# A change to a kernel

A Trainium2 kernel in Tile. Each change is traced through the code before it is run; then its result is given, and at the end why.

## The inputs

From the reference program:

~~~python
D_MODEL = 1024
BATCH = 1
SEQ = 256
DEPTH = 2
N_A_LAYERS = DEPTH // 2
N_B_LAYERS = DEPTH - N_A_LAYERS
MLSTM_HEADS = 4
MLSTM_INNER = 2 * D_MODEL
MLSTM_HEAD_DIM = MLSTM_INNER // MLSTM_HEADS
CONV_WIDTH = 4
MLSTM_CHUNK = 128
ATTN_HEADS = 16
ATTN_HEAD_DIM = D_MODEL // ATTN_HEADS
MOBA_BLOCK = 256
MOBA_TOPK = 3
MOBA_QCHUNK = 32
N_EXPERTS = 16
N_GROUPS = 4
EXPERTS_PER_GROUP = N_EXPERTS // N_GROUPS
MOE_TOPK = 2
D_FF_EXPERT = 512
MOE_ROW_BLOCK = 256
DEEPNORM_ALPHA = (2.0 * DEPTH) ** 0.25
DEEPNORM_BETA = (8.0 * DEPTH) ** -0.25
LN_EPS = 1e-5
N_MOD_PER_LAYER = 6
kernel_name = 'hybrid_mlstm_moba_groupmoe'
~~~

The reference program's inputs, by name, type and shape:

~~~text
x: float32 [1, 256, 1024]
c: float32 [1, 1024]
w_ada: float32 [1024, 14336]
b_ada: float32 [14336]
ln_g: float32 [2, 2, 1024]
ln_b: float32 [2, 2, 1024]
a_w_in: float32 [1, 1024, 4096]
a_conv_w: float32 [1, 4, 2048]
a_conv_b: float32 [1, 2048]
a_wq: float32 [1, 4, 512, 512]
a_wk: float32 [1, 4, 512, 512]
a_wv: float32 [1, 4, 512, 512]
a_w_if: float32 [1, 2048, 8]
a_b_if: float32 [1, 8]
a_gn_g: float32 [1, 2048]
a_skip: float32 [1, 2048]
a_w_out: float32 [1, 2048, 1024]
b_w_kv: float32 [1024, 2048]
b_wq: float32 [1, 1024, 1024]
b_wo: float32 [1, 1024, 1024]
moe_w_router: float32 [1024, 16]
moe_b_router: float32 [16]
moe_w_gate: float32 [2, 16, 1024, 512]
moe_w_up: float32 [2, 16, 1024, 512]
moe_w_down: float32 [2, 16, 512, 1024]
~~~

## The kernel

This version passes the check below. Parts that the changes do not touch are left out, as marked.

~~~python
from collections import deque
from contextlib import ExitStack
import numpy as np
import concourse.bass as bass
import concourse.tile as tile
from concourse import mybir
F32 = mybir.dt.float32
F32R = mybir.dt.float32r
BF16 = mybir.dt.bfloat16
I32 = mybir.dt.int32
AF = mybir.ActivationFunctionType
OP = mybir.AluOpType
AX = mybir.AxisListType
PSUM = bass.MemoryType.PSUM
P = 128
D = 1024
S = 256
NT = S // P
KD = D // P
DI = 2048
KI = DI // P
NH = 4
DH = DI // NH
AH = 16
E = 16
NG = 4
SLOTS = 64
ALPHA = (2.0 * 2) ** 0.25
EPS = 1e-5
RING = 10
RING2 = 11
EXTRA = 4
RATE = (0.9, 1.3, 0.9)
ON_PE = (2, 4, 12, 6)
WA = 3
WB = 3
AHEAD = 100
FIRST = 300
QZ = 3
LO_TAGS = ("yh", "yl", "aT", "shared")
SMALL = 1
LATE = 2
WARM = 5, 4
PIN = True
S0 = 1
GROUPS = 3
START = dict(p=(1, "P"), P=(0, "P"), v=(1, "V"), V=(0, "V"))
LOW = (), (2,), (2,), (2,)
SEQ = "dddvVd1xsd0dss", "dddvVd1xsd0dss", "dddvVd1xsd0dss"
FILL = 8, 4, 14
LEAD = 1, 4
PE_ORDER = 1, 0, 4, 3, 2
LAST = (0, 256), (256, 256), (512, 256), (768, 256)
PAST = 4
AT = 2, 6
BACC = dict(dynamic_dma_scratch_size=1024)
BIG = 1e30
def _columns(groups):
    at, span, o = {}, [], 0
    for g, names in enumerate(groups):
        o0 = o
        for n, w in names:
            at[n] = (g, o - o0, w)
            o += w
        span.append((o0, o - o0))
    return at, span, o
PC, PC_SPAN, NPC = _columns(((("c", KD), ("bada", 112), ("lng", 32), ("lnb", 32), ("wr", KD * E), ("br", E)),
                             (("cb", KI), ("gn", KI), ("skip", KI), ("cw", 4 * KI), ("wif", KI * 8), ("bif", 2))))
CS, CS_SPAN, NCS = _columns(((("ident", P), ("sel4", 1), ("iota", SLOTS), ("selr", E)),
                             (("hide", S), ("before", P), ("self", 12)), (("dist", 384),)))
def constants():
    a = np.zeros((P, NCS), np.float32)
    p = np.arange(P)[:, None]
    f = np.arange(P)[None, :]
    def put(name, v):
        g, o, w = CS[name]
        o += CS_SPAN[g][0]
        a[:, o:o + w] = v
    put("ident", np.eye(P))
    tri = np.where(p <= f, 0.0, BIG)
    put("hide", np.concatenate([tri, np.zeros((P, P))], 1))
    dd = (p - f).astype(np.float64)
    put("dist", np.concatenate([np.where(dd >= 0, dd, BIG), dd + P, np.where(dd >= 0, dd, BIG)], 1))
    put("before", (p < f))
    put("iota", np.arange(SLOTS)[None, :])
    put("sel4", p % 32 == 0)
    m = np.zeros((P, 12))
    for g in range(4):
        for j in range(4):
            m[32 * g + j, j] = 1
            m[32 * g + 4 + j, 4 + j] = 1
    put("self", m)
    m = np.zeros((P, E))
    for g in range(4):
        for j in range(E):
            m[32 * g + j, j] = 1
    put("selr", m)
    return a
class Ordered:
    pinned = False
    def __init__(self, tc, engine):
        self.tc, self.engine = tc, engine
    def __getattr__(self, name):
        f = getattr(self.engine, name)
        if not Ordered.pinned:
            return f
        def g(*a, **kw):
            return self.tc.keep_in_program_order(f(*a, **kw))
        return g
class Blocks:
    def __init__(self, parts):
        self.parts = parts
    def __getitem__(self, key):
        p, k, n = key
        size = self.parts[0].shape[1]
        i, j = (k, k + 1) if isinstance(k, int) else (k.start, k.stop)
        assert (j - 1) // size == i // size
        return self.parts[i // size][p, i % size if isinstance(k, int) else slice(i % size, (j - 1) % size + 1), n]
def body(tc, **aps):
    with ExitStack() as ctx:
        _body(ctx, tc, **aps)
def _body(ctx, tc, x, w_ada, a_w_in, a_wq, a_wk, a_wv, a_w_out, b_w_kv, b_wq, b_wo, moe_w_gate, moe_w_up,
          moe_w_down, pc, rows, cst, out):
    nc = tc.nc
    V, A, T = [Ordered(tc, e) for e in (nc.vector, nc.scalar, nc.tensor)]
    G = nc.gpsimd
    keep = ctx.enter_context(tc.tile_pool(name="keep", bufs=1))
    small = ctx.enter_context(tc.tile_pool(name="small", bufs=2))
    ring = ctx.enter_context(tc.tile_pool(name="ring", bufs=RING * 2))
    psA = ctx.enter_context(tc.tile_pool(name="psA", bufs=4, space=PSUM))
    psB = ctx.enter_context(tc.tile_pool(name="psB", bufs=4, space=PSUM))
    def bankA(name):
        return psA.tile([P, 512], F32, tag="A", name=name)
    def bankB(name):
        return psB.tile([P, 512], F32, tag="B", name=name)
    cs = {0: keep.tile([P, CS_SPAN[0][1]], F32, name="cs")}
    pk = {0: keep.tile([P, PC_SPAN[0][1]], F32, name="pk")}
    xt = keep.tile([P, NT, D], F32, name="xt")
    rw = keep.tile([P, P], F32, name="rw")
    G.memset(rw, 0.0)
    nc.sync.dma_start(pk[0][:, 0:KD], pc[:, 0:KD])
    def load_x(q):
        nc.sync.dma_start(xt[:, :, 256 * q:256 * q + 256], x[:, 256 * q:256 * q + 256].rearrange("(t p) d -> p t d", p=P))
    def C(name):
        g, o, w = CS[name]
        return cs[g][:, o:o + w]
    def K(name):
        g, o, w = PC[name]
        return pk[g][:, o:o + w]
    def load_group(pool, tiles, spans, src, g, queue=A):
        o, w = spans[g]
        tiles[g] = pool.tile([P, w], F32, name=f"group{len(tiles)}_{w}")
        queue.dma_start(tiles[g], src[:, o:o + w])
    ident = C("ident")
    more, plan = deque(), deque()
    work = []
    count = [0]
    def pieces(name, *srcs):
        count[0] += 1
        srcs = [src.rearrange("(k p) n -> p k n", p=P) for src in srcs]
        _, k, n = srcs[0].shape
        m = min(1024 // n, k)
        parts = [[] for _ in srcs]
        for i in range(k // m):
            for z, src in enumerate(srcs):
                pool = ring
                if plan and plan[0]:
                    pool = more[0]
                    more.rotate(-1)
                plan.rotate(-1)
                parts[z].append(pool.tile([P, m, n], F32, tag="w", name=f"{name}_{z}{i}"))
                nc.sync.dma_start(parts[z][i], src[:, m * i:m * i + m, :])
        return [Blocks(v) for v in parts]
    def piece(name, src):
        return pieces(name, src)[0]
    def more_rings(stack, n, name, side=None, lead=0):
        new = [stack.enter_context(tc.tile_pool(name=f"{name}{i}", bufs=1, side=side, reuse_waits="tile")) for i in range(n)]
        more.extendleft(new if side is None else new[::-1])
        make_plan(lead)
        def end():
            for p in new:
                more.remove(p)
            make_plan(0)
        stack.callback(end)
    def make_plan(lead):
        plan.clear()
        if more:
            n, m = 2 * RING + len(more) - lead, len(more)
            plan.extend([0] * lead + [(i + 1) * m // n - i * m // n for i in range(n)])
    def room(name, n):
        return [ring.tile([P, 1024], F32, tag="w", name=f"{name}{i}") for i in range(n)]
    def cols(w, j, name):
        v = [piece(f"{name}_{i}", w[512 * i:512 * i + 512, 512 * j:512 * j + 512]) for i in range(2)]
        return lambda k: v[k // 4][:, k % 4:k % 4 + 2, :]
    def split(pool, src, name, dst=None, low=None):
        if dst is None:
            dst = pool.tile([P, 2, 2, 512], F32R, tag="whl", name=name)
        with tc.high_priority(AHEAD):
            A.copy(dst[:, 0], src)
            (low or V).tensor_tensor(dst[:, 1], src, dst[:, 0].bitcast(F32), op=OP.subtract)
        return [(dst[:, 0, i, :], dst[:, 1, i, :]) for i in range(2)]
    def split_to(hi, lo, src):
        A.copy(hi, src)
        V.tensor_tensor(lo, src, hi.bitcast(F32), op=OP.subtract)
    def mm3(ps, l, r, start, stop):
        T.matmul(ps, l[0], r[0], start=start, stop=False, skip_group_check=True)
        T.matmul(ps, l[0], r[1], start=False, stop=False, skip_group_check=True)
        T.matmul(ps, l[1], r[0], start=False, stop=stop, skip_group_check=True)
    def block_cm(banks, w, act, start, stop):
        for c in range(4):
            o = banks[c // 2][:, 256 * (c % 2):256 * (c % 2) + 256]
            mm3(o, tuple(v[:, P * c:P * c + P] for v in w), act, start and c % 2 == 0, stop)
    def dense_cm(pool, w, ks, act, banks, name, part=None):
        for i in range(0, len(ks), 2):
            if part is not None and i not in part:
                continue
            pump()
            ws = split(pool, w(ks[i]), f"{name}{ks[i]}")
            for z in range(2):
                if z:
                    pump()
                block_cm(banks, ws[z], act(i + z), i + z == 0, i + z == len(ks) - 1)
    def dense_tm(pool, w, ks, act, banks, name):
        for i in range(0, len(ks), 2):
            pump()
            ws = split(pool, w(ks[i]), f"{name}{ks[i]}")
            for z in range(2):
                if z:
                    pump()
                for t in range(NT):
                    mm3(banks[t], act(i + z, t), ws[z], i + z == 0, i + z == len(ks) - 1)
    mod = keep.tile([P, 14, KD], F32, name="mod")
    coef = keep.tile([P, 8, KD], F32, name="coef")
    csil = K("c")
    epsc = keep.tile([P, 1], F32, name="epsc")
    warm = keep.tile([P, 1], F32, name="warm")
    wr = keep.tile([P, KD * E + E], F32, name="wr")
    rb = keep.tile([P, 2 * E], F32, name="rb")
    G.memset(wr, 0.0)
    ones = keep.tile([P, 1], F32, name="ones")
# ... lines 241 to 244 left out
    gaterow = {}
    before = keep.tile([P, P], BF16, name="before")
    onesq = keep.tile([P, 1], BF16, name="onesq")
    G.memset(onesq, 1.0)
    def stay_warm(n, name):
        if n:
            ps = bankB(f"warm{name}")
        for _ in range(n):
            tc.keep_in_program_order(T.matmul(ps, onesq.to_broadcast([P, P]), onesq.to_broadcast([P, 512]), start=True, stop=True))
    def shared(name):
        return keep.tile([P, 512], F32, tag="shared", name=name)
    def is_gate(j):
        return j < 12 and j % 3 == 2
    def ada_load(j, hf, i):
        return piece(f"ada{j}_{hf}_{i}", w_ada[512 * i:512 * i + 512, D * j + 512 * hf:D * j + 512 * hf + 512])
    def ada_sum(j, hf, red, accs):
# ... lines 261 to 269 left out
        if not is_gate(j):
            mr = small.tile([P, 256], F32, tag="cv", name=f"mr{j}_{hf}")
# ... lines 272 to 281 left out
    def ada_columns(j, hf, mr):
        pt = bankB(f"adat{j}_{hf}")
        q = slice(64 * hf, 64 * hf + 64)
        for b in range(2):
            T.transpose(pt[:, 64 * b:64 * b + 64], mr[q, P * b:P * b + P], ident[q, q])
        k = 4 * hf
        V.tensor_tensor(mod[:, j, k:k + 4].rearrange("p (g b) -> p b g", b=2),
                        pt[:, 0:P].rearrange("p (b g z) -> p b g z", b=2, g=2)[:, :, :, 0],
                        K("bada")[:, 8 * j + k:8 * j + k + 4].rearrange("p (g b) -> p b g", b=2), op=OP.add)
    def ada_end(j, hf, red, accs, delay):
        mr = ada_sum(j, hf, red, accs)
        for _ in range(delay):
            yield 0
        if not is_gate(j):
            ada_columns(j, hf, mr)
    def ada_steps(j, hf, nacc=1, delay=8):
        acc = [work[0].tile([P, 512], F32, tag="adacc", name=f"adacc{j}_{hf}_{i}") for i in range(nacc)]
# ... lines 299 to 309 left out
        for _ in range(delay):
            yield 0
        yield from ada_end(j, hf, ones.to_broadcast([P, 32]), acc, delay // 4)
    def ada_pe(j, hf, delay=2):
        ps = bankB(f"adapp{j}_{hf}")
        for i in range(2):
            w = ada_load(j, hf, i)
            for k in range(4):
                T.matmul(ps[32 * k:32 * k + 32, :], csil[:, 4 * i + k:4 * i + k + 1].to_broadcast([P, 32]), w[:, k, :],
                         start=(i == 0), stop=(i == 1))
        pr = work[0].tile([P, 512], F32, tag="adacc", name=f"adapr{j}_{hf}")
        A.copy(pr, ps)
        yield 8
        for _ in range(delay):
            yield 0
        yield from ada_end(j, hf, C("sel4").to_broadcast([P, 32]), [pr], delay)
    def run_all(g):
        for _ in g:
            pass
# ... lines 329 to 331 left out
    def step(g):
        try:
            return next(g)
        except StopIteration:
            return None
    def pump():
        for p in list(tail):
            if step(p[1]) is None:
                tail.remove(p)
        rate[1] = min(rate[1] + rate[0], 4.0)
        while todo and rate[1] >= 1:
            r = step(todo[0][1])
            if r:
                rate[1] -= r
            else:
                tail.append(todo.popleft())
    def ada_all(js=range(14)):
        for q in (tail, todo):
            for p in [p for p in q if p[0] in js]:
                run_all(p[1])
                q.remove(p)
    def queue(js, r):
        rate[0] = r
        todo.extend((j, (ada_pe if j in ON_PE else ada_steps)(j, hf)) for j in js for hf in range(2))
    def gate_rows(j):
        gt = keep.tile([P, D], F32, tag="gate", name=f"gate{j}")
        for h in range(2):
            pg = bankB(f"adag{j}_{h}")
            for g in range(2):
                q = 2 * h + g
                T.matmul(pg[:, 256 * g:256 * g + 256], ident[:, 32 * q:32 * q + 1].to_broadcast([P, P]), gaterow[j],
                         start=True, stop=True)
            A.activation(gt[:, 512 * h:512 * h + 512], pg, AF.Identity, bias=ones)
        return gt
    def coefs(i, ln, jsh, ks=slice(0, KD)):
        sc = coef[:, 2 * i, :]
        sh = coef[:, 2 * i + 1, :]
        V.tensor_scalar(sc[:, ks], mod[:, jsh + 1, ks], 1.0, None, op0=OP.add)
        if ln is None:
            V.tensor_copy(sh[:, ks], mod[:, jsh, ks])
        else:
            V.tensor_tensor(sh, sc, K("lnb")[:, 8 * ln:8 * ln + 8], op=OP.mult)
            V.tensor_tensor(sh, sh, mod[:, jsh, :], op=OP.add)
            V.tensor_tensor(sc, sc, K("lng")[:, 8 * ln:8 * ln + 8], op=OP.mult)
        return sc, sh
    def before_moe(layer):
# ... lines 378 to 382 left out
        t = small.tile([P, 2, KD, E], F32, tag="cv", name=f"wrt{layer}")
        for z, m in enumerate((sc, sh)):
            V.tensor_tensor(t[:, z], wk, m.unsqueeze(2).to_broadcast([P, KD, E]), op=OP.mult)
        ps = bankB(f"rb{layer}")
        T.matmul(ps[:, 0:2 * KD * E], ones.to_broadcast([P, P]), t.rearrange("p z k e -> p (z k e)"), start=True, stop=True)
        V.tensor_reduce(rb.rearrange("p (z e) -> p z e", z=2), ps[:, 0:2 * KD * E].rearrange("p (z k e) -> p z e k", z=2, k=KD),
                        axis=AX.X, op=OP.add)
        V.scalar_tensor_tensor(wr[:, 0:KD * E].rearrange("p (k e) -> p k e", e=E), rb[:, 0:E].unsqueeze(1).to_broadcast([P, KD, E]),
                               -1.0 / D, t[:, 0], op0=OP.mult, op1=OP.add)
        return gate
    def ln_rows(ln, t, scale):
        for q in range(2):
            for h in range(2):
                A.activation(t[q][:, 512 * h:512 * h + 512], ln_bank(ln, q, h, bankB), AF.Copy, scale=scale)
        return t
    def ln_bank(ln, q, h, bank):
        pg = bank(f"lnps{ln}_{q}_{h}")
        for z in range(4):
            r = 32 * q + 8 * ln + 4 * h + z
            T.matmul(pg[:, P * z:P * z + P], ident[:, r:r + 1].to_broadcast([P, P]), rw, start=True, stop=True)
        return pg
    def transposed(src, name, k2):
        pt = bankB(f"{name}{k2}")
        for kk in range(2):
            k = 2 * k2 + kk
            for t in range(NT):
                T.transpose(pt[:, 256 * kk + P * t:256 * kk + P * t + P], src[:, t, P * k:P * k + P], ident)
        return pt
    def modulated(src, emit, name):
        for k2 in range(KD // 2):
            pt = transposed(src, name, k2)
            for kk in range(2):
                emit(2 * k2 + kk, pt[:, 256 * kk:256 * kk + 256], k2 % 2)
    def affine(dst, ps, sc, sh, k, odd):
        if odd:
            V.tensor_scalar(dst, ps, sc[:, k:k + 1], sh[:, k:k + 1], op0=OP.mult, op1=OP.add)
        else:
            A.activation(dst, ps, AF.Identity, bias=sh[:, k:k + 1], scale=sc[:, k:k + 1])
    def affine_split(hi, lo, sc, sh, nm):
        def emit(k, ps, odd):
            t = small.tile([P, S], F32, tag="cv", name=f"{nm}{k}")
            affine(t, ps, sc, sh, k, odd)
            split_to(hi[:, k, :], lo[:, k, :], t)
        return emit
    def preload(func):
        ins = A.activation(warm, epsc, func)
        tc.keep_in_program_order(ins)
        return ins.ins
    def rstd_of(dst, var):
        A.activation(dst, var, AF.Sqrt, bias=epsc)
        V.reciprocal(dst, dst)
    def add_gated(t, o, n, y, gate, name, dst=xt):
        c = slice(o, o + n)
        tmp = small.tile([P, 512], F32, tag="lntmp", name=f"lntmp{name}{t}{o}")[:, 0:n]
        V.tensor_tensor(tmp, y, gate[:, c], op=OP.mult)
        V.tensor_tensor(dst[:, t, c], dst[:, t, c], tmp, op=OP.add)
    def ln_stats(src, t, name):
        st = small.tile([P, 4, 6], F32, tag="lnst", name=f"lnst{name}{t}")
        mv = small.tile([P, 2], F32, tag="lnmv", name=f"lnmv{name}{t}")
        rs = small.tile([P, 1], F32, tag="lnrs", name=f"lnrs{name}{t}")
        for i in range(4):
            V.bn_stats(st[:, i, :], src[:, t, 256 * i:256 * i + 256])
        V.bn_aggr(mv, st)
        rstd_of(rs, mv[:, 1:2])
        return mv[:, 0:1], rs
    def normalise(src, t, st, on_act=False):
        if on_act:
            nb = small.tile([P, 1], F32, tag="lnnb", name=f"lnnb{count[0]}_{t}")
            V.scalar_tensor_tensor(nb, st[0], -1.0, st[1], op0=OP.mult, op1=OP.mult)
            return A.activation(xt[:, t, :], src[:, t, :], AF.Identity, bias=nb, scale=st[1])
        return V.tensor_scalar(xt[:, t, :], src[:, t, :], st[0], st[1], op0=OP.subtract, op1=OP.mult)
    def ln_affine(row):
        for t in range(NT):
            G.tensor_tensor(xt[:, t, :], xt[:, t, :], row[0], op=OP.mult)
            G.tensor_tensor(xt[:, t, :], xt[:, t, :], row[1], op=OP.add)
    actx = ExitStack()
    wsp = actx.enter_context(tc.tile_pool(name="wsp", bufs=WA))
    work.append(actx.enter_context(tc.tile_pool(name="worka", bufs=2)))
    pa = actx.enter_context(tc.tile_pool(name="pa", bufs=1))
    pe = actx.enter_context(tc.tile_pool(name="pe", bufs=1))
    ph = pe.tile([P, KD, S], F32R, tag="hh", name="hh")
    xc, vall = {}, {}
    for n in PE_ORDER:
        if n == 4:
            pl_ = pe.tile([P, KD, S], F32R, name="hl")
        else:
            xc[n] = pe.tile([P, 4, S], F32, tag=f"xc{n}", name=f"xc{n}")
            vall[n] = pe.tile([P, NT, DH], F32, tag=f"v{n}", name=f"v{n}")
    ptx = ExitStack()
    pt1 = ptx.enter_context(tc.tile_pool(name="pt", bufs=1, side="right"))
    sT = pe.tile([P, NH, 384], F32, name="sT")
    wif = pe.tile([P, KI, 32], F32, name="wif")
    G.memset(wif, 0.0)
# ... lines 476 to 480 left out
    def start_ada_load(q):
        for m in (1, 0):
            wada[m, q] = piece(f"ada{m}_{q}", w_ada[:, D * m + 256 * q:D * m + 256 * q + 256])
            if m and q == 0:
                nc.sync.dma_start(cs[0][:, 0:P + 1], cst[:, 0:P + 1])
                load_x(0)
                nc.sync.dma_start(pk[0][:, KD:], pc[:, KD:PC_SPAN[0][1]])
            elif m:
                load_x(q)
    def start_sum(q, m, eng):
        w = wada[m, q]
        if eng == "P":
            ps = bankB(f"adas{m}_{q}")
            acc = [work[0].tile([P, 256], F32, tag="adacc", name=f"adacs{m}_{q}")]
            for k in range(KD):
                g = 32 * (k % 4)
                T.matmul(ps[g:g + 32, 0:256], csil[:, k:k + 1].to_broadcast([P, 32]), w[:, k, :],
                         start=(k < 4), stop=(k >= 4), skip_group_check=True)
                if q == 0 and k % 4 == 3:
                    stay_warm(FILL[1], f"{m}{k}")
            with tc.high_priority(FIRST):
                A.copy(acc[0], ps[:, 0:256])
        else:
            two = work[0].tile([P, 2, 256], F32, tag="adacc", name=f"adacs{m}_{q}")
            acc = [two[:, 0], two[:, 1]]
            with tc.high_priority(FIRST):
                for k in range(KD):
# ... lines 508 to 510 left out
                    else:
                        V.scalar_tensor_tensor(a, w[:, k, :], c, a, op0=OP.mult, op1=OP.add)
        sums[m, q] = acc, C("sel4") if eng == "P" else ones
    def start_mod(q, m):
        acc, red = sums[m, q]
        pt = bankB(f"adat{m}_{q}")
        with tc.high_priority(FIRST):
            for b in range(2):
                for i, a in enumerate(acc):
                    T.matmul(pt[:, b:b + 1], a[:, P * b:P * b + P], red, start=(i == 0), stop=(i == len(acc) - 1))
            k = slice(2 * q, 2 * q + 2)
            if m:
                V.scalar_tensor_tensor(sc[:, k], pt[:, 0:2], 1.0, K("bada")[:, KD + 2 * q:KD + 2 * q + 2], op0=OP.add, op1=OP.add)
            else:
                V.tensor_tensor(sh[:, k], pt[:, 0:2], K("bada")[:, k], op=OP.add)
    def start_x(q):
        x_ = small.tile([P, 2, S], F32, tag="lntmp", name=f"xT0_{q}")
        A.copy(x_, transposed(xt, "tx", q).rearrange("p (k s) -> p k s", k=2))
        return x_
    def start_emit(q, x_):
        with tc.high_priority(FIRST):
            t = [small.tile([P, S], F32, tag="cv", name=f"aff0_{q}_{kk}") for kk in range(2)]
            for kk in range(2):
                k = 2 * q + kk
                affine(ph[:, k, :], x_[:, kk, :], sc, sh, k, 0)
                affine(t[kk], x_[:, kk, :], sc, sh, k, 1)
            for kk in range(2):
                k = 2 * q + kk
                V.tensor_tensor(pl_[:, k, :], t[kk], ph[:, k, :].bitcast(F32), op=OP.subtract)
    def start_split(q):
        h = sum(z == q for z, _ in halves)
        halves[q, h] = split(wsp, win[h, 2 * q], f"win{h}_{2 * q}", low=G if h in LOW[q] else None)
    def start_loads(q):
        for h in range(3):
            win[h, 2 * q] = piece(f"win{h}_{q}", a_w_in[256 * q:256 * q + 256, 512 * h:512 * h + 512])[:, 0:2, :]
        if q == GROUPS:
            load_group(pa, pk, PC_SPAN, pc, 1, nc.sync)
            G.tensor_copy(wif[:, :, 0:8], K("wif").rearrange("p (k j) -> p k j", j=8))
            nc.sync.dma_start(cs[0][:, P + 1:], cst[:, P + 1:CS_SPAN[0][1]])
            load_group(pa, cs, CS_SPAN, cst, 1, nc.sync)
            nc.sync.dma_start(rw[0:96, :], rows)
            G.tensor_copy(before, C("before"))
    def start_dense(q, hs=range(3)):
        for h in hs:
            ws = halves[q, h] if (q, h) in halves else split(wsp, win[h, 2 * q], f"win{h}_{2 * q}")
            for z in range(2):
                k = 2 * q + z
                block_cm(banks[h], ws[z], hact(k), k == 0, k == KD - 1)
                yield
# ... lines 560 to 572 left out
    for _ in range(3 - S0):
# ... lines 574 to 592 left out
        for _ in dense:
# ... lines 594 to 597 left out
    def xm_part(h, banks=None):
# ... lines 599 to 601 left out
        xm = pt1.tile([P, 4, 3 + S], F32, tag="xm", name=f"xm{h}")
# ... lines 603 to 605 left out
        mh = pt1.tile([P, 4, S], F32R, tag="mh", name=f"mh{h}")
        ml = pt1.tile([P, 4, S], F32R, tag="ml", name=f"ml{h}")
        split_to(mh, ml, xm[:, :, 3:3 + S])
        cw = K("cw").rearrange("p (j k) -> p j k", j=4)
        cv = pa.tile([P, 4, S], F32, tag="q", name=f"cv{h}")
        for j in range(4):
            for c in range(4):
                n = 4 * h + c
                if j == 0:
                    A.activation(cv[:, c, :], xm[:, c, 0:S], AF.Identity, bias=K("cb")[:, n:n + 1], scale=cw[:, 0, n:n + 1])
                else:
                    V.scalar_tensor_tensor(cv[:, c, :], xm[:, c, j:j + S], cw[:, j, n:n + 1], cv[:, c, :], op0=OP.mult, op1=OP.add)
        A.activation(xc[h], cv, AF.Silu)
        ch = pa.tile([P, 4, S], F32R, tag="ch", name=f"ch{h}")
        cl = pt1.tile([P, 4, S], F32R, tag="cl", name=f"cl{h}")
        split_to(ch, cl, xc[h])
        return mh, ml, ch, cl
    def qkv_part(h, parts):
        mh, ml, ch, cl = parts
        wv, wq, wk = [(lambda v: lambda k: v[:, k:k + 2, :])(piece(f"w{n}{h}", w[h])) for n, w in (("v", a_wv), ("q", a_wq), ("k", a_wk))]
        banks = [bankA(f"v{h}_{t}") for t in range(NT)]
# ... lines 627 to 629 left out
        qT = pa.tile([P, 4, S], F32, tag="q", name=f"qT{h}")
        kT = pa.tile([P, 4, S], F32, tag="k", name=f"kT{h}")
# ... lines 632 to 643 left out
    def gates_part():
        pif = bankB("pif")
        for i in range(4):
            for g in range(4):
                T.matmul(pif[32 * g:32 * g + 32, 0:S], wif[:, 4 * i + g, :], xc[i][:, g, :], start=(i == 0), stop=(i == 3))
        sif = pa.tile([P, S], F32, name="sif")
        V.tensor_copy(sif, pif[:, 0:S])
        pg2 = bankB("pgates")
        T.matmul(pg2[0:NH, 0:S], C("self")[:, 0:4], sif, start=True, stop=True)
        T.matmul(pg2[0:NH, S:2 * S], C("self")[:, 4:8], sif, start=True, stop=True)
        r1 = [small.tile([NH, 2, S], F32, tag="lntmp", name=f"grow{i}") for i in range(2)]
        gi, gf, ge, gu = [r1[i // 2][:, i % 2, :] for i in range(4)]
        gl, gd = [small.tile([NH, S], F32, tag="cv", name=f"growa{i}") for i in range(2)]
        gb, gz = gd, sif[0:NH, :]
        gg, gm = ge, gu
        V.tensor_scalar(gi, pg2[0:NH, 0:S], K("bif")[0:NH, 0:1], None, op0=OP.add)
        V.tensor_scalar(gf, pg2[0:NH, S:2 * S], K("bif")[0:NH, 1:2], None, op0=OP.add)
        V.scalar_tensor_tensor(ge, gf, -1.0, gf, op0=OP.mult, op1=OP.min)
        A.activation(ge, ge, AF.Exp)
        V.tensor_scalar(gu, ge, 1.0, None, op0=OP.add)
        A.activation(gl, gu, AF.Ln)
        V.tensor_scalar(gd, gu, -1.0, None, op0=OP.add)
        V.tensor_tensor(gd, ge, gd, op=OP.subtract)
        V.reciprocal(gu, gu)
        V.tensor_tensor(gd, gd, gu, op=OP.mult)
        V.tensor_tensor(gl, gl, gd, op=OP.add)
        V.scalar_tensor_tensor(gf, gf, 0.0, gl, op0=OP.min, op1=OP.subtract)
        G.memset(gz, 0.0)
        V.tensor_tensor_scan(gb, gf, gz, 0.0, op0=OP.add, op1=OP.add)
        V.tensor_tensor(gg, gi, gb, op=OP.subtract)
        gM = pa.tile([P, S], F32, name="gM")
        G.memset(gM, 0.0)
        V.tensor_tensor_scan(gM[0:NH, :], gg, gz, 0.0, op0=OP.max, op1=OP.max)
        V.tensor_tensor(gm, gb, gM[0:NH, :], op=OP.add)
        A.activation(gm, gm, AF.Exp, scale=-1.0)
        pcol = bankB("pgcol")
        for t in range(NT):
            T.transpose(pcol[:, 8 * t:8 * t + 4], gg[:, P * t:P * t + P], ident[0:NH, 0:NH])
            T.transpose(pcol[:, 8 * t + 4:8 * t + 8], gm[:, P * t:P * t + P], ident[0:NH, 0:NH])
        gcol = pa.tile([P, NT, 8], F32, name="gcol")
        V.tensor_copy(gcol, pcol[:, 0:16].rearrange("p (t j) -> p t j", t=2))
        return gM, gcol
    def decay_part(h, gM, gcol):
        hide = C("hide")
        pm = bankB(f"pm{h}")
        T.matmul(pm[:, 0:S], ident[:, h:h + 1].to_broadcast([P, P]), gM, start=True, stop=True)
        arg = small.tile([P, 384], F32, tag="lntmp", name=f"arg{h}")
        V.scalar_tensor_tensor(arg[:, 0:S], pm[:, 0:S], gcol[:, 0, h:h + 1], hide, op0=OP.subtract, op1=OP.max)
        V.scalar_tensor_tensor(arg[:, S:384], pm[:, P:S], gcol[:, 1, h:h + 1], hide[:, 0:P], op0=OP.subtract, op1=OP.max)
        A.activation(arg, arg, AF.Exp, scale=-1.0)
        V.tensor_tensor(sT[:, h, :], sT[:, h, :], arg, op=OP.mult)
    for _ in start_dense(3, range(1)):
        pass
    parts = xm_part(0, banks[0])
    for _ in start_dense(3, range(1, 3)):
# ... lines 699 to 703 left out
        parts = nxt
# ... lines 705 to 709 left out
    def z_dense(h, part):
        if h not in zs:
            zs[h] = cols(a_w_in, 4 + h, f"wz{h}"), [(bankA if h < 2 else bankB)(f"z{h}_{i}") for i in range(2)]
        dense_cm(wsp, zs[h][0], range(KD), hact, zs[h][1], f"wz{h}_", part)
    def z_out(h):
        sz = pa.tile([P, 4, S], F32, tag=("q", "k")[h % 2], name=f"sz{h}")
        for i in range(2):
            A.activation(sz[:, 2 * i:2 * i + 2, :], zs[h][1][i].rearrange("p (a b) -> p a b", a=2), AF.Silu)
        return sz
    def z_part(h):
        z_dense(h, range(KD))
        return z_out(h)
# ... lines 722 to 729 left out
    dr = small.tile([P, S], F32, tag="cv", name="denrow")
# ... lines 731 to 734 left out
    den = pa.tile([P, NT, NH], F32, name="den")
    pdv = pdt[:, 0:S].rearrange("p (t h z) -> p t h z", t=NT, h=NH)[:, :, :, 0]
    V.scalar_tensor_tensor(den, pdv, -1.0, gcol[:, :, 4:8], op0=OP.mult, op1=OP.max)
    V.tensor_tensor(den, den, pdv, op=OP.max)
    V.reciprocal(den, den)
    den2 = pa.tile([P, NT, NH], F32, name="den2")
    V.tensor_tensor(den2, den, den, op=OP.mult)
    def num_part(h):
# ... lines 743 to 749 left out
        mv = small.tile([P, NT, 2], F32, tag="gnmv", name=f"gnmv{h}")
        for t in range(NT):
            st = small.tile([P, 6], F32, tag="gnst", name=f"gnst{h}_{t}")
            V.bn_stats(st, nums[t])
            V.bn_aggr(mv[:, t, :], st)
        sg = small.tile([P, NT], F32, tag="sg", name=f"sg{h}")
# ... lines 756 to 758 left out
        hn = pa.tile([P, NT, DH], F32, tag="ch", name=f"hn{h}")
        nb = small.tile([P, NT], F32, tag="gnnb", name=f"gnnb{h}")
# ... lines 761 to 764 left out
    def act_part(h, hn):
        hl = []
        def room_for():
            for n in ("v", "xc"):
                hl.append(pe.tile([P, 4, S], F32R, tag=f"{n}{h % 2}", name=f"a{n}{h}"))
        def split_half(c2):
            c = slice(2 * c2, 2 * c2 + 2)
            split_to(hl[0][:, c, :], hl[1][:, c, :], sz[h][:, c, :])
        if h >= 2:
            room_for()
        for c2 in range(2):
# ... lines 776 to 780 left out
            for c in range(2):
                n = 4 * h + 2 * c2 + c
                u = small.tile([P, S], F32, tag="cv", name=f"u{n}")
                A.activation(u, pt[:, 256 * c:256 * c + 256], AF.Copy, scale=K("gn")[:, n:n + 1])
                V.scalar_tensor_tensor(u, xc[h][:, n % 4, :], K("skip")[:, n:n + 1], u, op0=OP.mult, op1=OP.add)
# ... lines 786 to 794 left out
    def wout_load(h):
        return [piece(f"wout{h}_{hf}", a_w_out[512 * h:512 * h + 512, 512 * hf:512 * hf + 512]) for hf in range(2)]
    def wout_part(h, w, ahl):
        ws = {}
        late = pe.tile([P, 2, 2, 512], F32R, tag="hh", name="wlate") if h == 3 else None
# ... lines 800 to 829 left out
    def moe(layer, y, gate1, last):
        ln0 = 2 * layer
        jm = 6 * layer + 3
        with ExitStack() as mc:
            pm = mc.enter_context(tc.tile_pool(name=f"pm{layer}", bufs=1, reuse_waits="tile"))
            p2 = mc.enter_context(tc.tile_pool(name=f"pmd{layer}", bufs=2, reuse_waits="tile"))
            more_rings(mc, 2 * RING2 - len(more), f"ring2{layer}_", lead=LEAD[layer])
            sc, sh = coef[:, 2, :], coef[:, 3, :]
            pl = bankB(f"pl{layer}")
            xT = pm.tile([P, NT, KD, P], F32, tag="xe", name=f"xT{layer}")
            xh = pm.tile([P, NT, D], F32R, tag="acc", name=f"xh{layer}")
            xl = {(t, h): (keep if n == "shared" else pm).tile([P, 512], F32R, tag=n, name=f"xl{layer}_{t}{h}")
                  for (t, h), n in zip(((0, 0), (0, 1), (1, 0), (1, 1)), LO_TAGS)}
            lg = pm.tile([P, NT, E], F32, name=f"lg{layer}")
            for t in range(NT):
                for h in range(2):
                    add_gated(t, 512 * h, 512, y[t][h], gate1, f"m{layer}")
                for h in range(2):
                    pt = bankB(f"th{layer}_{t}{h}")
                    for k in range(4):
                        T.transpose(pt[:, P * k:P * k + P], xt[:, t, 512 * h + P * k:512 * h + P * k + P], ident)
                    A.copy(xT[:, t, 4 * h:4 * h + 4, :], pt.rearrange("p (k s) -> p k s", k=4))
                pr = bankB(f"pr{layer}_{t}")
# ... lines 853 to 855 left out
                lr = small.tile([P, P], F32, tag="cv", name=f"lr{layer}_{t}")
                V.tensor_copy(lr, pr[:, 0:P])
                T.matmul(pl[:, E * t:E * t + E], lr, C("selr"), start=True, stop=True)
                st = ln_stats(xt, t, f"m{layer}")
                V.scalar_tensor_tensor(lg[:, t, :], pl[:, E * t:E * t + E], st[1], rb[:, E:], op0=OP.mult, op1=OP.add)
# ... lines 861 to 863 left out
            def split_x(t):
                with tc.issue_after(end):
                    A.copy(xh[:, t, :], xt[:, t, :])
                for h in range(2):
                    c = slice(512 * h, 512 * h + 512)
                    G.tensor_tensor(xl[t, h], xt[:, t, c], xh[:, t, c].bitcast(F32), op=OP.subtract)
            split_x(0)
            def sm(nm, shape, dt=F32):
                return pm.tile([P] + shape, dt, name=f"{nm}_{layer}")
            def bc(t, n):
                return t.unsqueeze(len(t.shape)).to_broadcast(list(t.shape) + [n])
            pe = sm("pexp", [NT, E])
            s1 = sm("s1", [NT])
            s2 = sm("s2", [NT])
# ... lines 878 to 887 left out
            def losses(dst, s):
                for d, ge, lt in ((1, 0, 1), (2, 2, 2), (3, 1, 0)):
                    V.tensor_tensor(dst[:, :, d:4, ge], s[:, :, 0:4 - d], s[:, :, d:4], op=OP.is_ge)
                    V.tensor_tensor(dst[:, :, 0:4 - d, lt], s[:, :, 0:4 - d], s[:, :, d:4], op=OP.is_lt)
# ... lines 892 to 919 left out
            W = sm("W", [NT, E])
# ... lines 921 to 926 left out
            def onehot(q):
                oh = ohs[q] = pm.tile([P, NT, 4, SLOTS], F32R, tag="oh", name=f"onehot{layer}_{q}")
                for t in range(NT):
                    V.tensor_tensor(oh[:, t], bc(pos[:, t, 4 * q:4 * q + 4], SLOTS),
                                    C("iota").unsqueeze(1).to_broadcast([P, 4, SLOTS]), op=OP.is_equal)
# ... lines 932 to 940 left out
            def slots(t, e, n):
                return ohs[e // 4][:, t, e % 4:e % 4 + n, :].rearrange("p e s -> p (e s)")
            def gather(q):
                xe = pm.tile([P, KD, 256], F32, tag="xe", name=f"xe{layer}_{q}")
                for k2 in range(KD // 2):
                    if q:
                        hi = pm.tile([P, NT, S], F32R, tag=("yh", "aT")[k2 % 2], name=f"ghi{layer}_{q}{k2}")
                        lo = (small if k2 % 2 else pm).tile([P, NT, S], F32R, tag=("yl", "lntmp")[k2 % 2], name=f"glo{layer}_{q}{k2}")
# ... lines 949 to 966 left out
            def slots_T(b):
                pt = bankB(f"oT{layer}_{b}")
                for t in range(NT):
                    T.transpose(pt[:, P * t:P * t + P], slots(t, 2 * b, 2).bitcast(F32), ident)
                for t in range(NT):
                    T.matmul(pt[:, 256:256 + E], slots(t, 2 * b, 2).bitcast(F32), W[:, t, :], start=(t == 0), stop=(t == NT - 1))
                ohT[b] = p2.tile([P, S], F32R, tag="ohT", name=f"ohT{layer}_{b}")
                V.tensor_copy(ohT[b], pt[:, 0:S])
                for z in range(2):
                    V.tensor_copy(wsl[64 * z:64 * z + 64, b:b + 1], pt[64 * z:64 * z + 64, 256 + 2 * b + z:257 + 2 * b + z])
            def chunks(b):
                return ((0, 512), (512, 512)) if b < E // 2 - SMALL else LAST
# ... lines 979 to 985 left out
            def load(b, part, ahead=0):
                n = max(i for i, (c, p, _) in enumerate(order) if (c, p) == (b, part)) + 1 + ahead
                for c, p, i in order[len(ws):n]:
                    if p < 2:
                        src = [(moe_w_gate, moe_w_up)[p][layer, 2 * c + z, 512 * i:512 * i + 512, :] for z in range(2)]
                    else:
                        o, w = chunks(c)[i]
                        src = [moe_w_down[layer, 2 * c + z, :, o:o + w] for z in range(2)]
                    ws[c, p, i] = pieces(f"w{layer}_{c}_{p}{i}", *src)
            def gate_up(b, xe, p, name, between=None, bank=bankA):
                ps = bank(f"{name}{layer}_{b}")
                for k in range(KD):
                    if between and k == KD // 2:
                        between()
                    for z in range(2):
                        T.matmul(ps[64 * z:64 * z + 64, :], xe[:, k, P * (b % 2) + 64 * z:P * (b % 2) + 64 * z + 64],
                                 ws[b, p, k // 4][z][:, k % 4, :], start=(k == 0), stop=(k == KD - 1))
                return ps
            def gated(b, pg):
                a = shared(f"a{layer}_{b}")
                A.activation(a, pg, AF.Silu)
                return a
            def up_part(b, xe, a):
                pu = gate_up(b, xe, 1, "pu")
                V.tensor_tensor(a, a, pu, op=OP.mult)
            def transposed_a(b, a, tag="aT"):
                pt = bankB(f"aT{layer}_{b}")
                for k in range(4):
                    T.transpose(pt[:, P * k:P * k + P], a[:, P * k:P * k + P], ident)
                aT = pm.tile([P, 4, P], F32, tag=tag, name=f"aT{layer}_{b}")
                A.copy(aT, pt.rearrange("p (k s) -> p k s", k=4))
                return aT
            def down(b, h, py, aT):
                for k in range(4):
                    for z in range(2):
                        T.matmul(py[64 * z:64 * z + 64, :], aT[:, k, 64 * z:64 * z + 64], ws[b, 2, h][z][:, k, :],
                                 start=(k == 0), stop=(k == 3))
            def combine(b, h, y):
                o, w = chunks(b)[h]
                for t in range(NT):
                    po = bankB(f"po{layer}_{b}_{t}{h}")[:, 0:w]
                    oh = ohT[b][:, P * t:P * t + P]
                    if b == last_b:
                        T.matmul(po, oh.bitcast(F32), y, start=True, stop=True)
                        V.tensor_tensor(acc[:, t, o:o + w], acc[:, t, o:o + w], po, op=OP.add)
                    else:
                        for i in range(2):
                            T.matmul(po, oh, y[i], start=i == 0, stop=i == 1)
                        add_gated(t, o, w, po, gate, f"e{layer}_{b}_", acc)
            def outputs(b, h, py):
                o, w = chunks(b)[h]
                if b == last_b:
                    if not yg:
                        yg.append(pm.tile([P, D], F32, tag="xe", name=f"yg{layer}"))
                    y = yg[0][:, o:o + w]
                    V.scalar_tensor_tensor(y, py, wsl[:, b:b + 1], gate[:, o:o + w], op0=OP.mult, op1=OP.mult)
                    return y
                yh, yl = [pm.tile([P, w], F32R, tag=n, name=f"{n}{layer}_{b}_{h}") for n in ("yh", "yl")]
                A.activation(yh, py, AF.Copy, scale=wsl[:, b:b + 1])
                V.scalar_tensor_tensor(yl, py, wsl[:, b:b + 1], yh.bitcast(F32), op0=OP.mult, op1=OP.subtract)
                return yh, yl
            yg = []
            def down_part(*pairs):
                held = None
                for b, aT in pairs:
                    for h, (o, w) in enumerate(chunks(b)):
                        py = bankA(f"py{layer}_{b}_{h}")[:, 0:w]
                        down(b, h, py, aT)
                        if held:
                            combine(*held)
                        held = b, h, outputs(b, h, py)
                combine(*held)
            def overflow():
                with tc.tile_pool(name=f"ov{layer}", bufs=1) as po_:
# ... lines 1060 to 1063 left out
                    def next_w():
                        turn[0] += 1
                        return wts[turn[0] % 4]
# ... lines 1067 to 1073 left out
                    cnt = po_.tile([P, 1], F32, name=f"ocnt{layer}")
                    V.memset(cnt, 0.0)
                    with tc.For_i(0, E, 1) as e:
                        sel = po_.tile([P, E], F32, name=f"osel{layer}")
                        wc = po_.tile([P, NT], F32, name=f"owc{layer}")
                        V.tensor_scalar(sel, C("iota")[:, 0:E], cnt, None, op0=OP.is_equal)
                        V.tensor_scalar(cnt, cnt, 1.0, None, op0=OP.add)
                        for t in range(NT):
                            s2 = po_.tile([P, E], F32, name=f"os2{layer}_{t}")
                            V.tensor_tensor(s2, W2[:, t, :], sel, op=OP.mult)
                            V.tensor_reduce(wc[:, t:t + 1], s2, axis=AX.X, op=OP.add)
                        for t in range(NT):
# ... lines 1086 to 1100 left out
                            for h in range(2):
# ... lines 1102 to 1108 left out
                                tmp = small.tile([P, 512], F32, tag="lntmp", name=f"oy{layer}_{t}{h}")
# ... lines 1110 to 1116 left out
            acc = pm.tile([P, NT, D], F32, tag="acc", name=f"acc{layer}")
# ... lines 1118 to 1123 left out
            def rest():
                n = nc.values_load(mxi[0:1, 0:1], min_val=0, max_val=S)
                with tc.If(n > SLOTS):
                    overflow()
# ... lines 1128 to 1165 left out
    wsp = bctx.enter_context(tc.tile_pool(name="wspb", bufs=WB, reuse_waits="tile"))
    pbh = bctx.enter_context(tc.tile_pool(name="pbh", bufs=1, reuse_waits="tile"))
    pb3 = bctx.enter_context(tc.tile_pool(name="pb3", bufs=3, reuse_waits="tile"))
    work[0] = bctx.enter_context(tc.tile_pool(name="workb", bufs=2, reuse_waits="tile"))
    pb = bctx.enter_context(tc.tile_pool(name="pb", bufs=1, reuse_waits="tile"))
    ptq = ctx.enter_context(ExitStack())
    pq = ptq.enter_context(tc.tile_pool(name="pq", bufs=1, side="right"))
    qh = pq.tile([P, KD, S], F32R, name="qh")
    ql = pq.tile([P, KD, S], F32R, name="ql")
    kh = pb.tile([P, KD, S], F32R, name="kh")
    kl = pb.tile([P, KD, S], F32R, name="kl")
# ... lines 1177 to 1179 left out
    kT = pbh.tile([P, KD, S], F32, tag="kT", name="bkT")
    vv = pbh.tile([P, NT, D], F32, tag="vv", name="bv")
    qs = [pb.tile([P, 2, S], F32, name=f"qs{i}") for i in range(QZ)]
    load_group(pb, cs, CS_SPAN, cst, 2)
    dist = C("dist")
    def k_part(i):
        w = cols(b_w_kv, i, f"wk_{i}")
        banks = [bankA(f"bk{i}_{c}") for c in range(2)]
        dense_cm(wsp, w, range(KD), lambda k: (kh[:, k, :], kl[:, k, :]), banks, f"bk{i}_")
        for c in range(2):
            A.copy(kT[:, 4 * i + 2 * c:4 * i + 2 * c + 2, :], banks[c].rearrange("p (a b) -> p a b", a=2))
    def v_part(i):
        w = cols(b_w_kv, 2 + i, f"wv_{i}")
        banks = [bankA(f"bv{i}_{t}") for t in range(NT)]
        dense_tm(wsp, w, range(KD), lambda k, t: (kh[:, k, P * t:P * t + P], kl[:, k, P * t:P * t + P]), banks, f"bv{i}_")
        for t in range(NT):
            A.copy(vv[:, t, 512 * i:512 * i + 512], banks[t])
    def q_part(i):
        w = cols(b_wq, i, f"wq_{i}")
        banks = [bankA(f"bq{i}_{c}") for c in range(2)]
        dense_cm(wsp, w, range(KD), lambda k: (qh[:, k, :], ql[:, k, :]), banks, f"bq{i}_")
        for c2 in range(2):
            V.tensor_scalar(qs[(2 * i + c2) % QZ], banks[c2].rearrange("p (a b) -> p a b", a=2), 0.125, None, op0=OP.mult)
    def scores(e):
        q = qs[(e // 2) % QZ]
        sb = pb3.tile([P, 2, 384], F32, tag="sb", name=f"sb{e}")
# ... lines 1206 to 1213 left out
        mx = small.tile([P, NT, 2], F32, tag="mx", name=f"mx{e}")
        sm_ = small.tile([P, NT, 2], F32, tag="smx", name=f"smx{e}")
        parts = [(t, par, slice(P * t, P + S * t)) for t in range(NT) for par in range(2)]
# ... lines 1217 to 1224 left out
    def attend(e, sb, bank=bankA):
        po = bank(f"bo{e}")
        pT = []
        for par in range(2):
# ... lines 1229 to 1232 left out
            pT.append(work[0].tile([P, 384], F32, tag="pT", name=f"bpT{h}"))
# ... lines 1234 to 1245 left out
    lnrow = pbh.tile([P, 2, D], F32, tag="oh", name="lnrow")
    ln_affine(ln_rows(1, [lnrow[:, q, :] for q in range(2)], ALPHA))
    oh_ = pbh.tile([P, KD, S], F32R, tag="oh", name="oh_")
    ol_ = pbh.tile([P, KD, S], F32R, name="ol_")
# ... lines 1250 to 1275 left out
    def wo_mm(t, hf, k, wp):
        mm3(yB[t][hf], (oh_[:, k, P * t:P * t + P], ol_[:, k, P * t:P * t + P]), wp, k == 0, k == KD - 1)
# ... lines 1278 to 1288 left out
    late = [pbh.tile([P, 2, 2, 512], F32R, tag=n, name=f"{n}_wo") for n in ("kT", "vv")]
# ... lines 1290 to 1302 left out
_BIG = ['x', 'w_ada', 'a_w_in', 'a_wq', 'a_wk', 'a_wv', 'a_w_out', 'b_w_kv', 'b_wq', 'b_wo', 'moe_w_gate', 'moe_w_up',
        'moe_w_down']
_OUT = (S, D)
# ... lines 1306 to 1315 left out
    parts = dict(c=ch(i["c"]), bada=ch(i["b_ada"][None]), lng=ch(i["ln_g"].reshape(4, D)), lnb=ch(i["ln_b"].reshape(4, D)),
                 cb=ch(i["a_conv_b"]), gn=ch(i["a_gn_g"]), skip=ch(i["a_skip"]), cw=ch(i["a_conv_w"][0]),
                 wif=ck(i["a_w_if"][0]), wr=ck(i["moe_w_router"]), bif=b, br=np.broadcast_to(i["moe_b_router"][None], (P, E)))
# ... lines 1319 to 1322 left out
def kernel(**inputs):
# ... lines 1324 to 1328 left out
    for n, a in arr.items():
        feeds[f"in_{n}_dram"] = a
        args[n] = nc.dram_tensor(f"in_{n}_dram", a.shape, mybir.dt.from_np(a.dtype), kind="ExternalInput").ap()
    args["out"] = nc.dram_tensor("out_0_dram", _OUT, F32, kind="ExternalOutput").ap()
# ... lines 1333 to 1337 left out
~~~

## The check

Each version is built for the chip and then run in the instruction-level simulator with its race detector on. The run must end, and the outputs must be finite and agree with the reference within bounds. A version can fail by a data race, a semaphore race, a deadlock, NaN or inf, wrong values, a read of memory that it has not written, or a refusal by the build. The simulator fills memory that was never written with NaN and refuses most reads of bytes that still belong to an earlier tile. Tile gives a tile its slot at its first write; tiles of one tag take their slots in the order in which the code first writes them, while other ready work may be reordered; a deadlock over slots is found when the kernel is built.

## Change 1, to the kernel above

~~~diff
--- before.py
+++ after.py
@@ -28,7 +28,7 @@
 ALPHA = (2.0 * 2) ** 0.25
 EPS = 1e-5
 RING = 10
-RING2 = 11
+RING2 = 21
 EXTRA = 4
 RATE = (0.9, 1.3, 0.9)
 ON_PE = (2, 4, 12, 6)
@@ -65,8 +65,8 @@
         span.append((o0, o - o0))
     return at, span, o
 PC, PC_SPAN, NPC = _columns(((("c", KD), ("bada", 112), ("lng", 32), ("lnb", 32), ("wr", KD * E), ("br", E)),
-                             (("cb", KI), ("gn", KI), ("skip", KI), ("cw", 4 * KI), ("wif", KI * 8), ("bif", 2))))
-CS, CS_SPAN, NCS = _columns(((("ident", P), ("sel4", 1), ("iota", SLOTS), ("selr", E)),
+                             (("wif", KI * 8), ("cb", KI), ("gn", KI), ("skip", KI), ("cw", 4 * KI), ("bif", 2))))
+CS, CS_SPAN, NCS = _columns(((("ident", P), ("sel4", 1), ("iota", SLOTS), ("selr", E), ("pick", 20), ("low", 1)),
                              (("hide", S), ("before", P), ("self", 12)), (("dist", 384),)))
 def constants():
     a = np.zeros((P, NCS), np.float32)
@@ -84,6 +84,13 @@
     put("before", (p < f))
     put("iota", np.arange(SLOTS)[None, :])
     put("sel4", p % 32 == 0)
+    m = np.zeros((P, 20))
+    for r in range(16):
+        m[r, r] = m[64 + r, r] = 1
+    for q in range(4):
+        m[32 * q, 16 + q] = m[32 * q + 16, 16 + q] = 1
+    put("pick", m)
+    put("low", -((p % 32) // 16))
     m = np.zeros((P, 12))
     for g in range(4):
         for j in range(4):
@@ -138,6 +145,8 @@
     xt = keep.tile([P, NT, D], F32, name="xt")
     rw = keep.tile([P, P], F32, name="rw")
     G.memset(rw, 0.0)
+    lnr = keep.tile([P, 512], F32R, name="lnr")
+    pick = keep.tile([P, 20], F32R, name="pick")
     nc.sync.dma_start(pk[0][:, 0:KD], pc[:, 0:KD])
     def load_x(q):
         nc.sync.dma_start(xt[:, :, 256 * q:256 * q + 256], x[:, 256 * q:256 * q + 256].rearrange("(t p) d -> p t d", p=P))
@@ -355,12 +364,15 @@
         todo.extend((j, (ada_pe if j in ON_PE else ada_steps)(j, hf)) for j in js for hf in range(2))
     def gate_rows(j):
         gt = keep.tile([P, D], F32, tag="gate", name=f"gate{j}")
+        hi = small.tile([P, 256], F32R, tag="cv", name=f"gh{j}")
+        hl = small.tile([P, 256], F32R, tag="cv", name=f"gl{j}")
+        V.tensor_copy(hi, gaterow[j])
+        V.scalar_tensor_tensor(hl, hi.bitcast(F32), C("low"), gaterow[j], op0=OP.mult, op1=OP.add)
         for h in range(2):
             pg = bankB(f"adag{j}_{h}")
             for g in range(2):
                 q = 2 * h + g
-                T.matmul(pg[:, 256 * g:256 * g + 256], ident[:, 32 * q:32 * q + 1].to_broadcast([P, P]), gaterow[j],
-                         start=True, stop=True)
+                T.matmul(pg[:, 256 * g:256 * g + 256], pick[:, 16 + q:17 + q].to_broadcast([P, P]), hl, start=True, stop=True)
             A.activation(gt[:, 512 * h:512 * h + 512], pg, AF.Identity, bias=ones)
         return gt
     def coefs(i, ln, jsh, ks=slice(0, KD)):
@@ -397,9 +409,8 @@
         return t
     def ln_bank(ln, q, h, bank):
         pg = bank(f"lnps{ln}_{q}_{h}")
-        for z in range(4):
-            r = 32 * q + 8 * ln + 4 * h + z
-            T.matmul(pg[:, P * z:P * z + P], ident[:, r:r + 1].to_broadcast([P, P]), rw, start=True, stop=True)
+        r = 8 * q + 2 * ln + h
+        T.matmul(pg, pick[:, r:r + 1].to_broadcast([P, P]), lnr, start=True, stop=True)
         return pg
     def transposed(src, name, k2):
         pt = bankB(f"{name}{k2}")
@@ -471,8 +482,6 @@
     ptx = ExitStack()
     pt1 = ptx.enter_context(tc.tile_pool(name="pt", bufs=1, side="right"))
     sT = pe.tile([P, NH, 384], F32, name="sT")
-    wif = pe.tile([P, KI, 32], F32, name="wif")
-    G.memset(wif, 0.0)
     win = {}
     banks = [[(bankA, bankB)[h // 2](f"xm{h}_{i}") for i in range(2)] for h in range(3)]
     hact = lambda k: (ph[:, k, :], pl_[:, k, :])
@@ -545,10 +554,16 @@
             win[h, 2 * q] = piece(f"win{h}_{q}", a_w_in[256 * q:256 * q + 256, 512 * h:512 * h + 512])[:, 0:2, :]
         if q == GROUPS:
             load_group(pa, pk, PC_SPAN, pc, 1, nc.sync)
-            G.tensor_copy(wif[:, :, 0:8], K("wif").rearrange("p (k j) -> p k j", j=8))
             nc.sync.dma_start(cs[0][:, P + 1:], cst[:, P + 1:CS_SPAN[0][1]])
             load_group(pa, cs, CS_SPAN, cst, 1, nc.sync)
-            nc.sync.dma_start(rw[0:96, :], rows)
+            nc.sync.dma_start(rw[64:96, :], rows[64:96, :])
+            lnf = pa.tile([P, 512], F32, tag="q", name="lnf")
+            G.memset(lnf, 0.0)
+            for o in (0, 64):
+                nc.sync.dma_start(lnf[o:o + 16, :], rows[0:64, :].rearrange("(r z) n -> r (z n)", z=4))
+            G.tensor_copy(lnr, lnf)
+            G.tensor_tensor(lnr[64:P, :], lnf[64:P, :], lnr[64:P, :].bitcast(F32), op=OP.subtract)
+            G.tensor_copy(pick, C("pick"))
             G.tensor_copy(before, C("before"))
     def start_dense(q, hs=range(3)):
         for h in hs:
@@ -645,7 +660,7 @@
         pif = bankB("pif")
         for i in range(4):
             for g in range(4):
-                T.matmul(pif[32 * g:32 * g + 32, 0:S], wif[:, 4 * i + g, :], xc[i][:, g, :], start=(i == 0), stop=(i == 3))
+                T.matmul(pif[32 * g:32 * g + 32, 0:S], pk[1][:, 32 * i + 8 * g:32 * i + 8 * g + 32], xc[i][:, g, :], start=(i == 0), stop=(i == 3))
         sif = pa.tile([P, S], F32, name="sif")
         V.tensor_copy(sif, pif[:, 0:S])
         pg2 = bankB("pgates")
@@ -833,7 +848,7 @@
         with ExitStack() as mc:
             pm = mc.enter_context(tc.tile_pool(name=f"pm{layer}", bufs=1, reuse_waits="tile"))
             p2 = mc.enter_context(tc.tile_pool(name=f"pmd{layer}", bufs=2, reuse_waits="tile"))
-            more_rings(mc, 2 * RING2 - len(more), f"ring2{layer}_", lead=LEAD[layer])
+            more_rings(mc, RING2 - len(more), f"ring2{layer}_", lead=LEAD[layer])
             sc, sh = coef[:, 2, :], coef[:, 3, :]
             pl = bankB(f"pl{layer}")
             xT = pm.tile([P, NT, KD, P], F32, tag="xe", name=f"xT{layer}")
~~~

### Trace

1. The diff, hunk by hunk.
 - `RING2` goes from 11 to 21, used further down as `RING2 - len(more)` in place of `2 * RING2 - len(more)`.
 - Host layouts: `wif` becomes first in PC group 1; CS group 0 gains `pick` (20 columns) and `low` (1).
 - `constants()` fills both new names.
 - New keep tiles: `lnr` [128,512] F32R and `pick` [128,20] F32R.
 - `gate_rows`: two new `cv` tiles and an F32R matmul.
 - `ln_bank`: one 512-wide F32R matmul in place of four.
 - The `wif` tile and its memset go.
 - `start_loads`: `rw` gets rows 64 to 95 only; `lnf` (pool `pa`, tag `q`) stages `lnr`; `pick` is copied.
 - `gates_part`: the stationary operand is now a slice of `pk[1]`.

2. PC layout. `_columns` now gives wif at 0, cb 128, gn 144, skip 160, cw 176, bif 240; the width stays 242. `K(name)` follows the table. The host `parts` dict is keyed by name, and its printed order already differed from the layout; the assembly lines are left out. Every printed reader goes through `K`, except the new literal in `gates_part`.

3. That literal: `pk[1][:, 32 * i + 8 * g:32 * i + 8 * g + 32]`. The old operand was block n = 4i+g, whose columns start at 8n = 32i+8g.
 - i=0, g=0: columns 0 to 31.
 - i=1, g=2: 48 to 79, and 8·6 = 48.
 - i=3, g=3: 120 to 151.

 Does the last run outside written data? It crosses into cb and eight gn columns of the same 242-column tile, all written by one `load_group`. This is why wif was moved to the front.

4. Those extra columns make rows 8 to 31 of each quadrant of `pif` nonzero, where zeros stood before. Does that leak? `sif` copies all 128 rows, then `C("self")` contracts them. Its ones sit only at rows 32g+j and 32g+4+j with j below 4, and those come from stationary columns 0 to 7, the true block. The rest is finite and multiplied by zero. The later `gz = sif[0:NH, :]` is memset before use. No leak.

5. CS group 0 widths: 128+1+64+16+20+1 = 230. The first load covers columns 0 to 128; the second, `cst[:, P + 1:CS_SPAN[0][1]]`, covers 129 to 229. So `pick` and `low` arrive in the second, which precedes `G.tensor_copy(pick, C("pick"))` in code; Tile adds the wait. `low` is `-((p % 32) // 16)`: 0 for rows 0 to 15 of a quadrant, −1 for rows 16 to 31.

6. LN rows. `rows[0:64, :].rearrange("(r z) n -> r (z n)", z=4)` is [16,512], each row contiguous in DRAM. Old row 32q+8ln+4h+z becomes row 8q+2ln+h, at column 128z.
 - q=0, ln=0, h=0 gives 0.
 - q=1, ln=1, h=0: old 40, new 10, and 40/4 = 10.
 - q=1, ln=3, h=1: old 60, new 15.

 `r = 8 * q + 2 * ln + h` agrees throughout. The output is 512 fp32, exactly one PSUM bank, with one `start=True`.

7. Does `lnr` hold a high and a low part? `G.memset(lnf, 0.0)` covers all partitions, then two DMAs fill rows 0 to 15 and 64 to 79. `G.tensor_copy(lnr, lnf)` rounds to F32R. The subtraction on `lnr[64:P]` leaves the residual in rows 64 to 79 and zeros elsewhere. `pick[:, r]` has ones at r and 64+r, so the sum is high plus residual. Output and second input are the same bytes, elementwise and on the same partitions, so each Q7 core reads only its own partitions. GpSimd writing F32R already occurs in `split_x`.

8. Who reads `rw` rows 0 to 63 now? The only printed reader was `ln_bank`, now moved. The rows remain zero from `G.memset(rw, 0.0)`, so a whole-tile contraction stays finite. Readers inside `ada_sum` are left out.

9. `lnf` shares tag `q`, bufs 1, with `cv0`. The first write of `lnf` is in `start_loads(3)`, before `xm_part(0)` writes `cv`. Its last reader is the GpSimd subtraction, which needs only two DMAs and the memset. Could the sync queue block on it? The two DMAs follow the memset, which depends on nothing later, and no release of `lnf` needs `cv0`. The removed `wif` copy likewise waited on a DMA there. No cycle appears.

10. `gate_rows`. `hi` is the rounded `gaterow[j]`; `hl = hi * low + gaterow[j]`. Rows 0 to 15 give g, rounded on write to hi; rows 16 to 31 give g − hi. Column 16+q of `pick` has ones at 32q and 32q+16, so the product is hi+lo of quadrant q.
 This needs row 32q+16 to equal row 32q. `ada_end` passes a [P,32] broadcast `red`, so the reduction by `red` alone yields 32 identical rows; whether anything is added to them for a gate is not printed. The lines that write `gaterow` are left out.

11. Operand rules there: `scalar_tensor_tensor` has both SBUF tensors starting at partition 0, and the pointer scalar `C("low")` is [P,1] fp32 at partition 0 too, so the VectorE start-quadrant erratum named in the Trainium skill (VectorE page) does not arise. Both matmul operands are F32R. A step-0 stationary was already used in fp32; the Trainium skill does not say that F32R differs.

12. Slots: `hi` and `hl` take both `cv` slots, 1 KiB each, the size already set by `wrt`. Can they wait on each other? `hi` is last read by the op that writes `hl`; `hl` is read by four matmuls that need only `pick` and PSUM. `before_moe` allocates its printed `t` separately. A surrounding holder of `cv` that outlives the call is not printed.

13. Rings. Slots in the MoE go from 20+22 to 20+21. `make_plan`: with lead 1, n = 40, m = 21, so 19 zeros plus the leading one make 20, cycle 41. With lead 4: n = 37, 16+4 = 20 zeros. The cycle still matches the slots. A block needs 8+8+8 = 24 tiles, less than 41; tiles are loaded in the list order of `order`, whose lines are left out.

14. Space. Keep grows by 2048+80+84 bytes before padding. In the mLSTM phase the removed `wif` (16·32·4 = 2048 bytes) offsets it, leaving about 164. In the MoE one 4 KiB ring goes, more than 2.2 KiB. The attention phase has only the growth; its total cannot be formed from the printed lines.

15. Weighing. Index arithmetic, splits and orderings all close. The riskiest new access is `hl` in `gate_rows`, reading row 32q+16 as the residual; the [P,32] broadcast `red` in `ada_end` supports it only for the reduction by `red` itself. Residual doubt lies with space in the attention phase and the unseen `gaterow` lines. The forecast is a pass.

Verdict before the run: it passes the check (chance of passing: 79 in 100).

### Result

The version deadlocked.

~~~text
DeadlockException: Deadlock detected!
Tile gl2_3145 (needed by I-3147, InstTensorScalarPtr from kernel.py::370) is waiting for a slot of tag 'cv' of pool 'small' (bufs=2); all of that tag's slots are held by gh2_3144, mr7_0_3138.
Tile lnps0_0_0_3397 (needed by I-3398, InstMatmult from kernel.py::413) is waiting for a slot of tag 'A' of pool 'psA' (bufs=4); all of that tag's slots are held by y0_0_2319, y0_1_2320, y1_0_2321, y1_1_2322.
Tile w0_2_00_10_3750 (needed by I-3751, InstDMACopy from kernel.py::181) is waiting for a slot of tag 'w' of pool 'ring' (bufs=20); all of that tag's slots are held by w0_0_00_00_3478, w0_0_00_10_3480, w0_0_00_11_3484, w0_0_01_10_3488, w0_0_01_11_3492, w0_0_10_10_3496, w0_0_10_11_3500, w0_0_11_10_3504, w0_0_11_11_3508, w0_0_20_00_3526, w0_0_20_01_3530, w0_0_21_00_3534, w0_0_21_01_3538, w0_1_00_10_3512, w0_1_00_11_3516, w0_1_01_01_3522, w0_1_10_00_3732, w0_1_10_01_3736, w0_1_11_00_3740, w0_1_11_01_3744.
Tile w0_2_00_11_3754 (needed by I-3755, InstDMACopy from kernel.py::181) is waiting for a slot of tag 'w' of pool 'ring20_16' (bufs=1); all of that tag's slots are held by w0_0_00_01_3482.
Tile w0_2_01_10_3758 (needed by I-3759, InstDMACopy from kernel.py::181) is waiting for a slot of tag 'w' of pool 'ring20_15' (bufs=1); all of that tag's slots are held by w0_0_01_00_3486.
Tile w0_2_01_11_3762 (needed by I-3763, InstDMACopy from kernel.py::181) is waiting for a slot of tag 'w' of pool 'ring20_14' (bufs=1); all of that tag's slots are held by w0_0_01_01_3490.
Tile w0_1_20_10_3766 (needed by I-3767, InstDMACopy from kernel.py::181) is waiting for a slot of tag 'w' of pool 'ring20_13' (bufs=1); all of that tag's slots are held by w0_0_10_00_3494.
Tile w0_1_20_11_3770 (needed by I-3771, InstDMACopy from kernel.py::181) is waiting for a slot of tag 'w' of pool 'ring20_12' (bufs=1); all of that tag's slots are held by w0_0_10_01_3498.
[cut]
~~~

## Trying a fix

The first line of the message says `gl2` (I-3147) needs a `cv` slot while `gh2` and `mr7_0` hold both. `gh2` cannot leave: I-3147 itself reads it. `mr7_0` comes from `ada_sum`; `ada_end` yields through its delay before `ada_columns` transposes it, evidently after this call, and first writes of one tag keep code order. The second allocation in `gate_rows` closes the cycle. The bank and ring lines likely follow from it; the list is cut. A repair must need one slot, outside `cv`: written in place under `lntmp`, whose printed holders are not kept across a yield. Step 7 also slips: counted from partition 64, Pool core 0 subtracts on partitions that core 4 copied; splitting that copy gives both the same cores.

~~~diff
--- before.py
+++ after.py
@@ -365,8 +365,7 @@
     def gate_rows(j):
         gt = keep.tile([P, D], F32, tag="gate", name=f"gate{j}")
-        hi = small.tile([P, 256], F32R, tag="cv", name=f"gh{j}")
-        hl = small.tile([P, 256], F32R, tag="cv", name=f"gl{j}")
-        V.tensor_copy(hi, gaterow[j])
-        V.scalar_tensor_tensor(hl, hi.bitcast(F32), C("low"), gaterow[j], op0=OP.mult, op1=OP.add)
+        hl = small.tile([P, 256], F32R, tag="lntmp", name=f"gl{j}")
+        V.tensor_copy(hl, gaterow[j])
+        V.scalar_tensor_tensor(hl, hl.bitcast(F32), C("low"), gaterow[j], op0=OP.mult, op1=OP.add)
         for h in range(2):
             pg = bankB(f"adag{j}_{h}")
@@ -562,5 +561,6 @@
             for o in (0, 64):
                 nc.sync.dma_start(lnf[o:o + 16, :], rows[0:64, :].rearrange("(r z) n -> r (z n)", z=4))
-            G.tensor_copy(lnr, lnf)
+            G.tensor_copy(lnr[0:64, :], lnf[0:64, :])
+            G.tensor_copy(lnr[64:P, :], lnf[64:P, :])
             G.tensor_tensor(lnr[64:P, :], lnf[64:P, :], lnr[64:P, :].bitcast(F32), op=OP.subtract)
             G.tensor_copy(pick, C("pick"))
~~~

`gate_rows` now takes one `lntmp` slot and no `cv` slot, so a delayed `mr` cannot block it. The 1 KiB tile fits the existing 2 KiB slot, so no space is added. The in-place form reads each element before writing it, giving the same high part and residual. Remaining risks are an unseen caller holding both `lntmp` slots, the rows of `gaterow`, and a later fault in rings or values that the deadlock hid. A pass is the likelier outcome. Chance of passing: 77 in 100.

The patched version passed the check.

The run confirms that the deadlock is gone; the patched version was not run on a chip. The patch cures it and keeps the whole change; `gate_rows` now shares `lntmp` slots, and Pool gains one copy. "A repair must need one slot, outside `cv`" is too strong: in place, the free `cv` slot would likely do. "Evidently after this call" guesses at an unprinted call. The `lnr` split plays no part in the deadlock, and no run tested it alone, so the pass does not show that it was needed.

## Why change 1 failed

A slot frees only after its tile's last reader, and tiles of one tag are first written in code order. The transposes in `ada_columns` that would free `mr7_0` write a bank of tag `B`. Emitted after the call, they must follow the first write of `adag2_0`, a bank of the same tag, and that matmul reads `gl2`; so they cannot be moved ahead of it. Before the change `gate_rows` wrote its matmuls straight from `gaterow[j]` and took no `cv` slot, so a suspended `ada_end` could hold one across the call without blocking it.

On a chip. The build stops while the instructions are being ordered, so no program exists and nothing reaches a chip.

The trace in hindsight. Step 12 went wrong. It checked only `hi`, `hl` and the printed `t` of `before_moe`, and closed with "A surrounding holder of `cv` that outlives the call is not printed". That is false: the line `mr = small.tile([P, 256], F32, tag="cv", ...)` in `ada_sum` and the `yield 0` loop in `ada_end` are printed. Step 10 had quoted `ada_end` for its `red` operand and missed the suspension. Step 15 repeated the error in "orderings all close" and placed the remaining doubt elsewhere.

What could have been shown before the run: with `small` at `bufs=2`, a call needing both slots cannot proceed while any suspended `ada_end` holds one, if that generator's next work is emitted after the call and first writes a bank of tag `B`, as the call does. A list of the printed `cv` users would have put `mr` beside `gh` and `gl`.

Step 7 was also wrong that each Q7 core reads only its own partitions in the subtraction on `lnr[64:P]`: cores are counted from the operand's start partition, while the copy before it started at 0. That did not decide this result, since the build stopped first. The recounts of steps 13 and 14 (cycle 41; 2212 − 2048 = 164 bytes before padding) hold.

To carry over. When a change adds tiles to an existing tag, count how many must be live at once and list every other holder of that tag, above all those kept across a generator's `yield`. If the new tiles and those holders together need more than `bufs` slots, the build deadlocks where a holder's last use must itself wait for the work of the new tiles.
